# A change to a kernel

A Trainium2 kernel in Tile. Each change is traced through the code before it is run; then its result is given, and at the end why.

## The inputs

From the reference program:

~~~python
D_MODEL = 1024
BATCH = 1
SEQ = 2048
DEPTH = 1
GLA_HEADS = 4
GLA_V_W = D_MODEL // 2
GLA_DV = GLA_V_W // GLA_HEADS
GLA_DK = GLA_DV // 2
GLA_QK_W = GLA_HEADS * GLA_DK
GLA_GATE_RANK = 16
GLA_LOGIT_NORM = 16.0
GLA_CHUNK = 64
RWKV_HEAD = 64
RWKV_W = D_MODEL // 2
RWKV_HEADS = RWKV_W // RWKV_HEAD
RWKV_DECAY_LORA = 64
RWKV_AAA_LORA = 64
RWKV_GATE_LORA = 128
RWKV_GN_EPS = RWKV_HEAD * 1e-5
GLA_SPLITS = (GLA_QK_W, GLA_QK_W, GLA_V_W, GLA_V_W, GLA_GATE_RANK, GLA_GATE_RANK)
RWKV_SPLITS = (RWKV_W, RWKV_W, RWKV_W, RWKV_DECAY_LORA, RWKV_AAA_LORA, RWKV_GATE_LORA)
GLA_PROJ_W = sum(GLA_SPLITS)
RWKV_PROJ_W = sum(RWKV_SPLITS)
GATE_PROJ_W = 2 * D_MODEL
N_PROJ = GLA_PROJ_W + RWKV_PROJ_W + GATE_PROJ_W
D_FF = ((8 * D_MODEL // 3) + 63) // 64 * 64
CONV_W = 3
NORM_EPS = 1e-6
HEAD_NORM_EPS = 1e-5
kernel_name = "bidir_gla_rwkv7_gated_hybrid"
~~~

The reference program's inputs, by name, type and shape:

~~~text
x: float32 [1, 2048, 1024]
norm1_g: float32 [1, 1024]
w_in: float32 [1, 1024, 5408]
gla_wa2_f: float32 [1, 16, 256]
gla_ba_f: float32 [1, 256]
gla_wa2_b: float32 [1, 16, 256]
gla_ba_b: float32 [1, 256]
gla_norm_g: float32 [1, 512]
gla_proj: float32 [1, 512, 1024]
rwkv_mu_prev: float32 [1, 1792]
rwkv_mu_next: float32 [1, 1792]
rwkv_w0_f: float32 [1, 512]
rwkv_w2_f: float32 [1, 64, 512]
rwkv_w0_b: float32 [1, 512]
rwkv_w2_b: float32 [1, 64, 512]
rwkv_a0: float32 [1, 512]
rwkv_a2: float32 [1, 64, 512]
rwkv_g2: float32 [1, 128, 512]
rwkv_k_k: float32 [1, 512]
rwkv_k_a: float32 [1, 512]
rwkv_r_k: float32 [1, 8, 64]
rwkv_ln_w: float32 [1, 512]
rwkv_ln_b: float32 [1, 512]
rwkv_proj: float32 [1, 512, 1024]
w_out: float32 [1, 1024, 1024]
norm2_g: float32 [1, 1024]
ffn_up: float32 [1, 1024, 5504]
ffn_conv_w: float32 [1, 3, 5504]
ffn_conv_b: float32 [1, 5504]
ffn_down: float32 [1, 2752, 1024]
norm_f_g: float32 [1024]
~~~

## The kernel

This version passes the check below. Parts that the changes do not touch are left out, as marked.

~~~python
from contextlib import ExitStack
import numpy as np
import concourse.bass as bass
import concourse.tile as tile
from concourse import mybir
F32 = mybir.dt.float32
F32R = mybir.dt.float32r
U32 = mybir.dt.uint32
I32 = mybir.dt.int32
BF16 = mybir.dt.bfloat16
LNEXP = "natural_log_exp_and_others"
AF = mybir.ActivationFunctionType
ALU = mybir.AluOpType
AX = mybir.AxisListType
PSUM = bass.MemoryType.PSUM
DRAM = bass.MemoryType.DRAM
P = 128
T = 2048
D = 1024
NB = 4
BT = 512
KT = 8
NTT = 16
DFF = 2752
NFT = 43
NAT = 22
NORM_EPS = 1e-6
HEAD_EPS = 1e-5
GN_EPS = 64e-5
KAPPA = 0.6065306597126334
PAIRS = ((0, 2), (1, 3), (4, 6), (5, 7))
RW = 1568
GT = 3360
# ... lines 34 to 50 left out
def _up_tiles():
    ar = np.arange
    t = []
    for i in range(21):
        t.append(ar(i * 128, i * 128 + 128))
        t.append(ar(DFF + i * 128, DFF + i * 128 + 128))
    t.append(np.concatenate([ar(2688, 2752), ar(DFF + 2688, DFF + 2752)]))
    return t
_VEC = {}
def _vec_layout():
    if _VEC:
        return _VEC
    n = 0
    for name, w in (("ba", 4), ("gng", 4), ("mp", 14), ("mn", 14), ("w0f", 4), ("w0b", 4), ("a0", 4), ("kk", 4),
                    ("ka", 4), ("rk", 4), ("lnw", 4), ("lnb", 4), ("cw0", 43), ("cw1", 43), ("cw2", 43), ("cb", 43)):
        _VEC[name] = (n, w)
        n += w
    _VEC["_n"] = n
    return _VEC
# ... lines 70 to 85 left out
def _pack(inputs):
# ... lines 87 to 117 left out
    L = _vec_layout()
    v = np.zeros((128, L["_n"]), np.float32)
    def put(name, m):
        o, wd = L[name]
        v[:, o:o + wd] = m
# ... lines 123 to 143 left out
def _body(tc, A, out, dump=None, upto=99):
    nc = tc.nc
    L = _vec_layout()
    sync = nc.sync
    base = ExitStack()
    def pool(stack, name, bufs=1, space=None, **kw):
        if space is None:
            return stack.enter_context(tc.tile_pool(name=name, bufs=bufs, **kw))
        return stack.enter_context(tc.tile_pool(name=name, bufs=bufs, space=space, **kw))
    dr = pool(base, "dr", space=DRAM)
    def scratch(name, shape):
        return dr.tile(shape, F32, name=name, tag=name)
# ... lines 156 to 164 left out
    d_bk = scratch("d_bk", [2, 128, 32, 4, 2, 64])
# ... lines 166 to 168 left out
    d_n = scratch("d_n", [8, 8, 128, 4, 64])
# ... lines 170 to 176 left out
    def cload(name, shape, dt=F32, key=None):
        t = const.tile(shape, dt, name=name)
        sync.dma_start(out=t, in_=A[key or name])
        return t
    ident = cload("ident", [128, 128], key="c_ident")
    vec = cload("vec", [128, L["_n"]], key="vec")
    def vc(name, i=0, rows=slice(0, 128)):
        o = L[name][0] + i
        return vec[rows, o:o + 1]
    bones = cload("bones", [128, 128], key="c_bones")
    gall = const.tile([128, 2, 32, 4], F32, name="gall")
    eps_ln = const.tile([128, 1], F32, name="eps_ln")
# ... lines 189 to 192 left out
    def split(hi, lo, src, lo_eng=None, hi_eng=None):
        (hi_eng or nc.scalar.copy)(out=hi, in_=src)
        (lo_eng or nc.vector).tensor_tensor(out=lo, in0=src, in1=hi.bitcast(F32), op=ALU.subtract)
    def load_w(src):
        raw = wp.tile([128, 1024], F32, name="wraw", tag="wraw", bufs=1)
        sync.dma_start(out=raw, in_=src)
        hi = wp.tile([128, 8, 128], F32R, name="whi", tag="whi", bufs=2)
        lo = wp.tile([128, 8, 128], F32R, name="wlo", tag="wlo", bufs=2)
        split(hi.rearrange("p a b -> p (a b)"), lo.rearrange("p a b -> p (a b)"), raw, lo_eng=nc.gpsimd)
        return hi, lo
    def mm3(ps, terms):
        n = len(terms)
        for ph in range(3):
            for i, (wh, wl, xh, xl) in enumerate(terms):
                nc.tensor.matmul(ps, (wh, wh, wl)[ph], (xh, xl, xh)[ph], start=(ph == 0 and i == 0), stop=(ph == 2 and i == n - 1))
    def rstd_of(pool_, ss, n, width, eps, tag):
        v = pool_.tile([128, width], F32, name=tag + "v", tag=tag + "v", bufs=2)
        nc.vector.tensor_scalar(out=v, in0=ss, scalar1=1.0 / n, scalar2=eps, op0=ALU.mult, op1=ALU.add)
        r = pool_.tile([128, width], F32, name=tag + "r", tag=tag + "r", bufs=2)
        t = pool_.tile([128, width], F32, name=tag + "t", tag=tag + "t", bufs=2)
# ... lines 213 to 215 left out
        for _ in range(3):
# ... lines 217 to 220 left out
    def norm(pool_, xt, gbc, tag):
        ss = pool_.tile([128, 2], F32, name=tag + "ss", tag=tag + "ss", bufs=2)
        for i in range(2):
            junk = ev.tile([128, 512], F32, name="ev", tag="ev")
            nc.scalar.activation(out=junk, in_=xt[:, i * 512:(i + 1) * 512], func=AF.Square, accum_out=ss[:, i:i + 1])
        nc.vector.tensor_tensor(out=ss[:, 0:1], in0=ss[:, 0:1], in1=ss[:, 1:2], op=ALU.add)
        r = rstd_of(pool_, ss[:, 0:1], D, 1, NORM_EPS, tag)
        nc.vector.scalar_tensor_tensor(out=xt, in0=xt, scalar=r, in1=gbc, op0=ALU.mult, op1=ALU.mult)
        return xt
    def norm_T(pool_, ps_pool, xt, gbc, hi, lo, c0, tag):
        xs = norm(pool_, xt, gbc, tag)
        for hf in range(2):
            pt = ps_pool.tile([128, 4, 128], F32, name=tag + "pt", tag=tag + "pt", bufs=2)
            for k in range(4):
                nc.tensor.transpose(pt[:, k, :], xs[:, (hf * 4 + k) * 128:(hf * 4 + k + 1) * 128], ident)
            oh = hi[:, hf * 4:hf * 4 + 4, c0:c0 + 128]
            ol = lo[:, hf * 4:hf * 4 + 4, c0:c0 + 128]
            nc.scalar.copy(out=oh, in_=pt)
            nc.vector.tensor_tensor(out=ol, in0=pt, in1=oh.bitcast(F32), op=ALU.subtract)
    s_h = ExitStack()
    hp = pool(s_h, "hp")
    hhi = [hp.tile([128, KT, BT], F32R, name=f"hhi{b}") for b in range(NB)]
    hlo = [hp.tile([128, KT, BT], F32R, name=f"hlo{b}") for b in range(NB)]
# ... lines 244 to 249 left out
    g1 = e0.tile([128, D], F32, name="g1")
    wvh = e0.tile([128, KT, 512], F32R, name="wvh")
    wvl = e0.tile([128, KT, 512], F32R, name="wvl")
    def load_wv():
        for k in range(0, KT, 2):
            raw = wp.tile([128, 1024], F32, name="wraw", tag="wraw", bufs=1)
            sync.dma_start(out=raw.rearrange("p (a b) -> p a b", a=2), in_=A["wv"][:, k:k + 2, :])
            split(wvh[:, k:k + 2, :].rearrange("p a b -> p (a b)"), wvl[:, k:k + 2, :].rearrange("p a b -> p (a b)"), raw, lo_eng=nc.gpsimd)
    def v_gemm(tt):
        b, sl = tt // 4, slice((tt % 4) * 128, (tt % 4) * 128 + 128)
        ps = pg.tile([128, 512], F32, name="pg", tag="pg")
        mm3(ps, [(hhi[b][:, k, sl], hlo[b][:, k, sl], wvh[:, k, :], wvl[:, k, :]) for k in range(KT)])
        o = ev.tile([128, 512], F32, name="ev", tag="ev")
        nc.scalar.copy(out=o, in_=ps)
        sync.dma_start(out=d_vg[tt * 128:(tt + 1) * 128, :], in_=o)
    for tt in range(NTT):
        xt = e0.tile([128, D], F32, name="xt", tag="xt", bufs=2)
# ... lines 267 to 277 left out
    def prefetch(src):
        if src is not None and src not in wq:
            wq[src] = load_w(A[src[0]][src[1]])
    def in_tile(m, dst, scale=None, silu=False, nxt=None):
        prefetch(("win", m))
        wh, wl = wq.pop(("win", m))
        for b in range(NB):
            if b == 1:
                prefetch(nxt)
            ps = pg.tile([128, 512], F32, name="pg", tag="pg")
            mm3(ps, [(wh[:, k, :], wl[:, k, :], hhi[b][:, k, :], hlo[b][:, k, :]) for k in range(KT)])
            o = ev.tile([128, 512], F32, name="ev", tag="ev")
# ... lines 290 to 298 left out
    raw = wp.tile([128, 1024], F32, name="wraw", tag="wraw", bufs=1)
    rv = raw[:, 0:256].rearrange("p (a b) -> p a b", a=8)
    sync.dma_start(out=rv, in_=A["waf"])
    whi = wp.tile([128, 8, 128], F32R, name="whi", tag="whi", bufs=2)
    nc.scalar.copy(out=whi[:, :, 0:32], in_=rv)
    nc.vector.tensor_tensor(out=whi[:, :, 32:64], in0=rv, in1=whi[:, :, 0:32].bitcast(F32), op=ALU.subtract)
    for b in range(NB):
        ps = pg.tile([128, 512], F32, name="pg", tag="pg")
# ... lines 307 to 309 left out
        o = ev.tile([128, 512], F32, name="ev", tag="ev")
        nc.scalar.copy(out=o[0:64, :], in_=ps[0:64, :])
# ... lines 312 to 315 left out
    gscan = gp.tile([128, 512], mybir.dt.bfloat16, name="gscan")
# ... lines 317 to 320 left out
    glow = gp.tile([128, 128], U32, name="glow")
    sync.dma_start(out=glow, in_=A["c_glow"])
    gdiag = gp.tile([128, 128], F32, name="gdiag")
    sync.dma_start(out=gdiag, in_=A["c_gdiag"])
    wa2 = gp.tile([64, 4, 128], F32, name="wa2")
    sync.dma_start(out=wa2, in_=A["wa2"])
    dec = gp.tile([128, 4, 16], F32, name="dec")
    b4 = [128, 4, 128]
    v4 = lambda t: t.rearrange("p (a b) -> p a b", a=4)
    def gla():
        for h in range(4):
            hs = dict(h=h)
            hs["qe"] = gp.tile([128, T], F32, name="qe", tag="qe")
            hs["comb"] = gp.tile([128, T], F32, name="comb", tag="comb")
            hs["S"] = S = gp.tile([128, 16, 128], F32, name="S", tag="S")
# ... lines 336 to 359 left out
    def gla_load(hs, b):
# ... lines 361 to 365 left out
        af = gp.tile([64, 512], F32, name="af", tag="af", bufs=1)
        sync.dma_start(out=af, in_=d_af[:, ts])
        q2 = gp.tile([128, 512], F32, name="q2", tag="q2", bufs=2)
        k2 = gp.tile([128, 512], F32, name="k2", tag="k2", bufs=2)
# ... lines 370 to 372 left out
        v = gp.tile([128, 4, 128], F32, name="v", tag="v", bufs=1)
        sync.dma_start(out=v, in_=d_vg[ts, h * 128:h * 128 + 128].rearrange("(c p) v -> p c v", p=128))
        return dict(af=af, q2=q2, k2=k2, v=v)
    def gla_gate(hs, b, cur):
# ... lines 377 to 379 left out
        z = gs.tile([128, 512], F32, name="z", tag="z")
        nc.tensor.matmul(z, wa2[:, h, :], af, start=True, stop=True)
        t1 = gp.tile([128, 512], F32, name="t1", tag="t1", bufs=2)
        la = gp.tile([128, 512], F32, name="la", tag="la", bufs=2)
# ... lines 384 to 391 left out
        rf = gp.tile([128, 3, 4], F32, name="rf", tag="rf", bufs=2)
# ... lines 393 to 398 left out
        ex = gp.tile([128, 3, 4], F32, name="ex", tag="ex", bufs=2)
# ... lines 400 to 408 left out
    def gla_scores(hs, b, cur):
        la, t1, k2 = cur["la"], cur["t1"], cur["k2"]
        ts = slice(b * BT, (b + 1) * BT)
        paf = gs.tile([128, 4, 128], F32, name="paf", tag="paf")
        pab = gs.tile([128, 4, 128], F32, name="pab", tag="pab")
        pkt = gs.tile([128, 4, 128], F32, name="pkt", tag="pkt")
# ... lines 415 to 420 left out
        nc.scalar.copy(out=v4(cb), in_=paf)
        nc.vector.copy_predicated(v4(cb), glow.unsqueeze(1).to_broadcast(b4), pab)
        nc.gpsimd.tensor_tensor(out=v4(cb), in0=v4(cb), in1=gdiag.unsqueeze(1).to_broadcast(b4), op=ALU.mult)
        kdt = gp.tile([128, 4, 128], F32, name="kdt", tag="kdt", bufs=1)
        nc.scalar.copy(out=kdt, in_=pkt)
        cur["kdt"] = kdt
    def gla_kv(hs, b, cur):
        h, S = hs["h"], hs["S"]
        kdt, v = cur["kdt"], cur["v"]
        pkv = gs.tile([128, 4, 128], F32, name="pkv", tag="pkv")
        for c in range(4):
            nc.tensor.matmul(pkv[:, c, :], kdt[:, c, :], v[:, c, :], start=True, stop=True)
        for c in range(4):
            n = b * 4 + c
            if n < 15:
                nc.vector.scalar_tensor_tensor(out=S[0:64, n + 1, :], in0=S[0:64, n, :], scalar=dec[0:64, h, n:n + 1], in1=pkv[0:64, c, :], op0=ALU.mult, op1=ALU.add)
        lo = 1 if b == 0 else 0
        nc.scalar.copy(out=S[64:128, b * 4 + lo - 1:b * 4 + 3, :], in_=pkv[64:128, lo:4, :])
    def gla_back(hs):
        h, S = hs["h"], hs["S"]
        for n in range(14, -1, -1):
            nc.vector.scalar_tensor_tensor(out=S[64:128, n, :], in0=S[64:128, n + 1, :], scalar=dec[64:128, h, n + 1:n + 2], in1=S[64:128, n, :], op0=ALU.mult, op1=ALU.add)
    def gla_out_a(hs, b):
        h, S, comb, qe = hs["h"], hs["S"], hs["comb"], hs["qe"]
        ts = slice(b * BT, (b + 1) * BT)
        v = gp.tile([128, 4, 128], F32, name="v2", tag="q2", bufs=2)
        sync.dma_start(out=v, in_=d_vg[ts, h * 128:h * 128 + 128].rearrange("(c p) v -> p c v", p=128))
        po = gs.tile([128, 4, 128], F32, name="po", tag="pkv")
# ... lines 449 to 452 left out
        o = gp.tile([128, 4, 128], F32, name="o", tag="t1", bufs=2)
        nc.scalar.copy(out=o, in_=po)
        ssum = gp.tile([128, 4], F32, name="ssum", tag="ssum", bufs=2)
        sq = gp.tile([128, 128], F32, name="sq", tag="kdt", bufs=1)
# ... lines 457 to 461 left out
    def gla_out_b(hs, b, o):
        h = hs["h"]
        ts = slice(b * BT, (b + 1) * BT)
        og = gp.tile([128, 512], F32, name="og", tag="k2", bufs=2)
        sync.dma_start(out=og, in_=d_gla[4 + h, :, ts])
        pt = gs.tile([128, 4, 128], F32, name="pot", tag="pkt")
        for c in range(4):
            nc.tensor.transpose(pt[:, c, :], o[:, c, :], ident)
        oo = gp.tile([128, 512], F32, name="oo", tag="la", bufs=2)
        nc.vector.scalar_tensor_tensor(out=oo, in0=pt.rearrange("p a b -> p (a b)"), scalar=vc("gng", h), in1=og, op0=ALU.mult, op1=ALU.mult)
        sync.dma_start(out=d_oa[h, :, ts], in_=oo)
    class Weave:
        def __init__(self):
            self.side = None
        def start(self, gen, ctx=None):
            self.side, self.ctx = gen, ctx
# ... lines 478 to 490 left out
        def main(self, gen):
            for _ in gen:
                self.step()
        def drain(self):
            while self.step():
                pass
    wv = Weave()
    order = [4, 5, 6, 7, 0, 1, 2, 3] + [8 + m for m in range(14)] + [22 + m for m in range(16)]
    def proj(i):
        m = order[i]
        nxt = ("win", order[i + 1]) if i + 1 < len(order) else None
        if m < 8:
            wv.main(in_tile(m, d_gla[m], scale=0.125 if m in (0, 2) else None, silu=m >= 4, nxt=nxt))
        elif m < 22:
            wv.main(in_tile(m, d_rw[m - 8], nxt=nxt))
        else:
            wv.main(in_tile(m, d_gate[m - 22], nxt=nxt))
# ... lines 508 to 521 left out
    lora = rp.tile([128, 2, 512], F32, name="lora")
    sync.dma_start(out=lora, in_=A["lora"])
    g2 = rp.tile([128, 512], F32, name="g2")
    sync.dma_start(out=g2, in_=A["g2"])
    rscan = rp.tile([128, 8, 65], BF16, name="rscan")
    nc.gpsimd.memset(rscan, 1.0)
    nc.gpsimd.memset(rscan[:, :, 0:1], 0.0)
    m0 = rp.tile([128, 14], F32, name="m0")
# ... lines 530 to 533 left out
    ka1 = rp.tile([128, 4], F32, name="ka1")
    nc.vector.tensor_scalar(out=ka1, in0=vec[:, oka:oka + 4], scalar1=-1.0, scalar2=1.0, op0=ALU.mult, op1=ALU.add)
    v8 = lambda t: t.rearrange("p (a b) -> p a b", a=8)
    def shifted(i, b, tag):
        pl_ = rp.tile([128, 514], F32, name="pl", tag="pl", bufs=2)
# ... lines 539 to 545 left out
        st = rp.tile([128, 512], F32, name=tag, tag=tag)
# ... lines 547 to 550 left out
    def rwkv_shared(b):
        ts = slice(b * BT, (b + 1) * BT)
        st = shifted(0, b, "sr")
        gl = shifted(1, b, "sk")
        last = nc.scalar.activation(out=gl, in_=gl, func=AF.Sigmoid)
        with tc.issue_after(last.ins):
            last = nc.scalar.activation(out=st[0:64, :], in_=st[0:64, :], func=AF.Tanh)
        sync.dma_start(out=d_twal[:, ts], in_=st)
        sync.dma_start(out=d_gls[:, ts], in_=gl)
        return last
    def rwkv_prep(p, b):
# ... lines 562 to 564 left out
        twal = rp.tile([128, 512], F32, name="twal", tag="twal")
        gls = rp.tile([128, 512], F32, name="gls", tag="gls")
# ... lines 567 to 572 left out
        last = act_tail[0]
        for d in range(2):
            pw = rs.tile([128, 512], F32, name="pw", tag="pw", bufs=2)
            nc.tensor.matmul(pw, lora[0:64, d, pc], twal[0:64, :], start=True, stop=True)
            sig = rp.tile([128, 8, 65], F32, name=f"sig{d}", tag=f"sig{d}")
# ... lines 578 to 581 left out
        pw = rs.tile([128, 512], F32, name="pw", tag="pw", bufs=2)
        nc.tensor.matmul(pw, lora[64:128, 0, pc], twal[64:128, :], start=True, stop=True)
        at = rp.tile([128, 512], F32, name="at", tag="at")
# ... lines 585 to 590 left out
        tmp = rp.tile([128, 512], F32, name="tmp", tag="tmp")
        kk = rp.tile([128, 512], F32, name="kkt", tag="kkt")
        nc.scalar.activation(out=tmp, in_=sk, func=AF.Square, scale=vc("kk", p))
        pn = rs.tile([128, 512], F32, name="pn", tag="pn", bufs=2)
        nc.tensor.matmul(pn, bones, tmp, start=True, stop=True)
# ... lines 596 to 600 left out
        kp = rp.tile([128, 512], F32, name="kp", tag="kp")
# ... lines 602 to 604 left out
        for d in range(2):
            sig = sg[d]
            cx = rp.tile([128, 8, 65], F32, name=f"cx{d}", tag=f"cx{d}")
# ... lines 608 to 614 left out
            ar = rp.tile([128, 8, 2, 64], F32, name="arbk", tag="arbk", bufs=3)
# ... lines 616 to 618 left out
            bk = rp.tile([128, 8, 2, 64], F32, name="arbk", tag="arbk", bufs=3)
# ... lines 620 to 626 left out
        pn = rs.tile([128, 512], F32, name="pn", tag="pn", bufs=2)
        nc.tensor.matmul(pn, g2[:, pc], gls, start=True, stop=True)
        o = ev.tile([128, 512], F32, name="ev", tag="ev")
        nc.scalar.copy(out=o, in_=pn)
# ... lines 631 to 633 left out
        nc.scalar.copy(out=v8(tmp), in_=v8(sv)[:, :, ::-1])
        for d, sx in enumerate((sv, tmp)):
            pv = rs.tile([128, 4, 128], F32, name="pv", tag="pv")
            for c in range(4):
                nc.tensor.transpose(pv[:, c, :], sx[:, c * 128:c * 128 + 128], ident)
            o = ev.tile([128, 512], F32, name="ev", tag="ev")
            nc.scalar.copy(out=o, in_=pv.rearrange("p a b -> p (a b)"))
            sync.dma_start(out=d_vt[d, ts, pc].rearrange("(c q) e -> q c e", q=128), in_=o.rearrange("p (a b) -> p a b", a=4))
        yield
        nc.vector.scalar_tensor_tensor(out=sr, in0=sr, scalar=vc("rk", p), in1=kp, op0=ALU.mult, op1=ALU.mult)
        pn = rs.tile([128, 512], F32, name="pn", tag="pn", bufs=2)
        nc.tensor.matmul(pn, bones, sr, start=True, stop=True)
        o = ev.tile([128, 512], F32, name="ev", tag="ev")
        nc.vector.tensor_tensor(out=o, in0=pn, in1=sv, op=ALU.mult)
# ... lines 648 to 650 left out
    def prep():
        for b in range(NB):
            act_tail[0] = rwkv_shared(b)
            yield
        for p in range(4):
            for b in range(NB):
                yield from rwkv_prep(p, b)
    act_tail = [pl]
    wv.start(prep())
# ... lines 660 to 667 left out
    s3 = ExitStack()
    cp = pool(s3, "cp", reuse_waits="tile")
    cq = pool(s3, "cq", space=PSUM)
    LA = 7
    mk = [cp.tile([128, 128], F32, name=f"mk{d}") for d in range(2)]
    sync.dma_start(out=mk[0], in_=A["c_mf"])
    sync.dma_start(out=mk[1], in_=A["c_mb"])
    TT = [cp.tile([128, 8, 4, 64], F32, name=f"TT{i}") for i in range(2)]
    for t in TT:
        nc.gpsimd.memset(t[32:64, :, :, 0:32], 0.0)
        nc.gpsimd.memset(t[96:128, :, :, 0:32], 0.0)
    qs = {}
    EV = (slice(0, 64), slice(64, 128))
    def chunk_of(s, d):
        return s if d == 0 else 31 - s
    def load_ops(s, d):
        c = chunk_of(s, d)
        Lt = cp.tile([128, 2, 4, 128], F32, name="Lt", tag="Lt", bufs=2 * LA + 3)
        sync.dma_start(out=Lt[0:64, 0], in_=d_ar[d, 0:64, c])
        sync.dma_start(out=Lt[64:128, 1], in_=d_ar[d, 64:128, c])
        bk = cp.tile([128, 4, 2, 64], F32, name="bk", tag="bk", bufs=3)
        sync.dma_start(out=bk, in_=d_bk[d, :, c])
        return Lt, bk
    def scores(s, d):
        Lt, bk = load_ops(s, d)
        Q = cp.tile([128, 4, 128], F32, name="Q", tag="Q", bufs=2 * (LA + 1))
        qs[(s, d)] = (Lt, Q)
        mb_ = mk[d].unsqueeze(1).to_broadcast([128, 4, 128])
        ps = [cq.tile([128, 4, 128], F32, name="psc", tag="psc", bufs=4) for _ in range(2)]
        for p in range(4):
            for e in range(2):
                nc.tensor.matmul(ps[e][:, p, :], bk[EV[e], p].rearrange("p a b -> p (a b)"), Lt[EV[e], e, p, :], start=True, stop=True)
        for e in range(2):
            rb, rk_ = EV[e], EV[1 - e]
            nc.vector.tensor_tensor(out=Q[rb], in0=ps[e][rb], in1=mb_[rb], op=ALU.mult)
            nc.scalar.copy(out=Lt[rk_, e], in_=ps[e][rk_])
            nc.gpsimd.tensor_tensor(out=Lt[rk_, e], in0=Lt[rk_, e], in1=mb_[rk_], op=ALU.mult)
        sync.dma_start(out=d_n[s // 4, (s % 4) * 2 + d], in_=Q[:, :, 0:64])
    bkq = {}
    def transp(s, d):
        bj = cp.tile([128, 4, 2, 64], F32, name="bj", tag="bj", bufs=2)
        sync.dma_start(out=bj, in_=d_bk[d, :, chunk_of(s, d)])
        bkt = cp.tile([128, 4, 128], F32, name="bkt", tag="bkt", bufs=4)
        pt = cq.tile([128, 4, 128], F32, name="ptr", tag="ptr")
        for p in range(4):
            nc.tensor.transpose(pt[:, p, :], bj[:, p].rearrange("p a b -> p (a b)"), ident)
        nc.scalar.copy(out=bkt, in_=pt)
        bkq[(s, d)] = bkt
    def invert(n):
        X = cp.tile([128, 32, 32], F32, name="XX", tag="XX")
        for e in range(2):
            for k in range(2):
                r0 = (e * 2 + k) * 32
                src = d_n[n, :, e * 64 + k * 32:e * 64 + k * 32 + 32, :, k * 32:k * 32 + 32]
                for sd in range(8):
                    sync.dma_start(out=X[r0 + sd * 4:r0 + sd * 4 + 4], in_=src[sd].rearrange("j p i -> p j i"))
        yield
        yield
        tm = cp.tile([128, 32, 32], F32, name="tm", tag="tm")
        for j in range(30, 0, -1):
            w = 31 - j
            o = tm[:, 0:j, 0:w]
            nc.vector.tensor_tensor(out=o, in0=X[:, 0:j, j:j + 1].to_broadcast([128, j, w]), in1=X[:, j:j + 1, j + 1:32].to_broadcast([128, j, w]), op=ALU.mult)
            nc.vector.tensor_tensor(out=X[:, 0:j, j + 1:32], in0=X[:, 0:j, j + 1:32], in1=o, op=ALU.add)
            if j % 3 == 0:
                yield
        nc.vector.memset(X.rearrange("p a b -> p (a b)")[:, 0:1024:33], 1.0)
        sync.dma_start(out=d_x[n, :, 0, :], in_=X.rearrange("p a b -> p (a b)"))
        nc.scalar.copy(out=tm, in_=X.rearrange("p a b -> p b a"))
        sync.dma_start(out=d_x[n, :, 1, :], in_=tm.rearrange("p a b -> p (a b)"))
        tt = TT[n % 2]
        xt = cp.tile([128, 32, 32], F32, name="XT", tag="tm")
        for e in range(2):
            for k in range(2):
                r0 = (e * 2 + k) * 32
                sync.dma_start(out=tt[e * 64 + k * 32:e * 64 + k * 32 + 32, :, :, k * 32:k * 32 + 32].rearrange("r a b c -> r (a b) c"),
                               in_=d_x[n, r0:r0 + 32, 0, :].rearrange("u (r c) -> r u c", r=32))
            sync.dma_start(out=xt[e * 64:e * 64 + 32], in_=d_x[n, e * 64:e * 64 + 32, 1, :].rearrange("u (r c) -> r u c", r=32))
        for _ in range(3):
            yield
        for hf in range(2):
            pz = cq.tile([128, 16, 32], F32, name="pz", tag="ptr")
            for u in range(16):
                sd, p = hf * 4 + u // 4, u % 4
                Q = qs[(n * 4 + sd // 2, sd % 2)][1]
                for e in range(2):
                    a0 = e * 64
                    nc.tensor.matmul(pz[a0 + 32:a0 + 64, u, :], Q[a0:a0 + 32, p, 32:64], xt[a0:a0 + 32, sd * 4 + p, :], start=True, stop=True)
            zs = cp.tile([128, 16, 32], F32, name="zs", tag="zs")
            nc.scalar.copy(out=zs[32:64], in_=pz[32:64])
            nc.vector.tensor_copy(out=zs[96:128], in_=pz[96:128])
            yield
            px = cq.tile([128, 16, 32], F32, name="px", tag="ptr")
            for u in range(16):
                sd, p = hf * 4 + u // 4, u % 4
                for e in range(2):
                    a0 = e * 64
                    nc.tensor.matmul(px[a0:a0 + 32, u, :], zs[a0 + 32:a0 + 64, u, :], tt[a0 + 32:a0 + 64, sd, p, 32:64], start=True, stop=True)
            for e in range(2):
                a0 = e * 64
                (nc.scalar.copy if e else nc.vector.tensor_copy)(
                    out=tt[a0:a0 + 32, hf * 4:hf * 4 + 4, :, 32:64], in_=px[a0:a0 + 32].rearrange("r (a b) c -> r a b c", a=4))
            yield
    def load_v(s, d):
        c = chunk_of(s, d)
        XU = cp.tile([128, 2, 2, 4, 64], F32, name="XU", tag=f"XU{d}", bufs=2)
        src = d_vt[d, c * 64:c * 64 + 64, :].rearrange("t (p e v) -> t e p v", p=4, e=2)
        for i in range(2):
            sync.dma_start(out=XU[64:128, i, 0], in_=src[:, 0])
            sync.dma_start(out=XU[0:64, i, 1], in_=src[:, 1])
        return XU
    nxt = [None, None]
    cur = [None, None]
    def st_W(s, d):
        Lt, Q = qs.pop((s, d))
        tt = TT[(s // 4) % 2][:, (s % 4) * 2 + d]
        XU = nxt[d]
        X, U = XU[:, 0], XU[:, 1]
        pw = cq.tile([128, 4, 64], F32, name="pw", tag=f"pc{d}")
        for p in range(4):
            for e in range(2):
                nc.tensor.matmul(pw[EV[e], p, :], Lt[:, e, p, 0:64], X[:, e, p, :], start=True, stop=True)
        W = cp.tile([128, 4, 64], F32, name="W", tag="W", bufs=2)
        nc.scalar.copy(out=W, in_=pw)
        cur[d] = (Lt, Q, tt, X, U, W)
    def st_U(s, d):
        Lt, Q, tt, X, U, W = cur[d]
        pu = cq.tile([128, 4, 64], F32, name="pu", tag=f"pc{d}")
        for p in range(4):
            for e in range(2):
                nc.tensor.matmul(pu[EV[e], p, :], tt[EV[e], p, :], W[EV[e], p, :], start=True, stop=True)
        nc.vector.tensor_copy(out=U[0:64, 0], in_=pu[0:64])
        nc.scalar.copy(out=U[64:128, 1], in_=pu[64:128])
    def st_S(s, d):
        Lt, Q, tt, X, U, W = cur[d]
        bkt = bkq.pop((s, d))
        c = chunk_of(s, d)
        pS = cq.tile([128, 4, 64], F32, name="pS", tag=f"pc{d}")
        for p in range(4):
            for e in range(2):
                nc.tensor.matmul(pS[EV[e], p, :], bkt[:, p, EV[e]], U[:, e, p, :], start=True, stop=True)
        X2 = nxt[d][:, 0]
        tmp = cp.tile([128, 4, 64], F32, name="stmp", tag="stmp", bufs=2)
        gb = gall[:, d, c, :].unsqueeze(2).to_broadcast([128, 4, 64])
        for e in range(2):
            nc.vector.tensor_tensor(out=tmp[EV[e]], in0=pS[EV[e]], in1=X[EV[e], e], op=ALU.add)
            nc.vector.tensor_tensor(out=X2[EV[e], e], in0=tmp[EV[e]], in1=gb[EV[e]], op=ALU.mult)
    def st_Y(s, d):
        Lt, Q, tt, X, U, W = cur[d]
        py = cq.tile([128, 4, 64], F32, name="py", tag="py")
        for p in range(4):
            for e in range(2):
                nc.tensor.matmul(py[EV[e], p, :], Lt[:, e, p, 64:128], X[:, e, p, :], start=True, stop=False)
            for e in range(2):
                nc.tensor.matmul(py[EV[e], p, :], Q[EV[e], p, 64:128], U[EV[e], e, p, :], start=False, stop=True)
        ys = cp.tile([128, 4, 64], F32, name="ys", tag="ys", bufs=2)
        nc.scalar.copy(out=ys, in_=py)
        sync.dma_start(out=d_y[d, chunk_of(s, d)], in_=ys.rearrange("p a b -> p (a b)"))
    def gn_out(tt):
        ya = cp.tile([128, 2, 4, 64], F32, name="ya", tag="ya")
        yb = cp.tile([128, 2, 4, 64], F32, name="yb", tag="yb")
        sync.dma_start(out=ya.rearrange("p a b c -> p a (b c)"), in_=d_y[0, 2 * tt:2 * tt + 2].rearrange("c p f -> p c f"))
        sync.dma_start(out=yb.rearrange("p a b c -> p a (b c)"), in_=d_y[1, 2 * tt:2 * tt + 2].rearrange("c p f -> p c f"))
        bon = cp.tile([128, 4, 128], F32, name="bon", tag="bon")
        gg = cp.tile([128, 4, 128], F32, name="gg", tag="gg")
        tsl = slice(tt * 128, tt * 128 + 128)
        sync.dma_start(out=bon, in_=d_bon[:, tsl].rearrange("(a p) t -> p a t", p=128))
        sync.dma_start(out=gg, in_=d_g[:, tsl].rearrange("(a p) t -> p a t", p=128))
        yield
        y8 = ya.rearrange("p a b c -> p (a b) c")
        nc.gpsimd.tensor_tensor(out=ya, in0=ya, in1=yb, op=ALU.add)
        mu = cp.tile([128, 8], F32, name="mu", tag="mu", bufs=2)
        yield
        nc.vector.tensor_reduce(out=mu, in_=y8, axis=AX.X, op=ALU.add)
        nc.vector.tensor_scalar(out=mu, in0=mu, scalar1=1.0 / 64, scalar2=None, op0=ALU.mult)
        nc.vector.tensor_tensor(out=y8, in0=y8, in1=mu.unsqueeze(2).to_broadcast([128, 8, 64]), op=ALU.subtract)
        sq = cp.tile([128, 8, 64], F32, name="ysq", tag="yb")
        nc.scalar.activation(out=sq, in_=y8, func=AF.Square)
        yield
        nc.vector.tensor_reduce(out=mu, in_=sq, axis=AX.X, op=ALU.add)
        r = rstd_of(cp, mu, 64, 8, GN_EPS, "rn")
        nc.gpsimd.tensor_tensor(out=y8, in0=y8, in1=r.unsqueeze(2).to_broadcast([128, 8, 64]), op=ALU.mult)
        yield
        yield
        pt = cq.tile([128, 2, 2, 2, 64], F32, name="pty", tag="ptr")
        for c in range(2):
            for q in range(2):
                nc.tensor.transpose(pt[:, c, q].rearrange("p a b -> p (a b)"), ya[:, c, 2 * q:2 * q + 2, :].rearrange("p a b -> p (a b)"), ident)
        o = cp.tile([128, 4, 128], F32, name="oB", tag="yb")
        for q in range(2):
            for e in range(2):
                i = 2 * q + e
                nc.scalar.activation(out=o[:, i, :].rearrange("p (c t) -> p c t", c=2), in_=pt[:, :, q, e, :], func=AF.Identity, scale=vc("lnw", i), bias=vc("lnb", i))
        nc.gpsimd.tensor_tensor(out=o, in0=o, in1=bon, op=ALU.add)
        nc.gpsimd.tensor_tensor(out=o, in0=o, in1=gg, op=ALU.mult)
        sync.dma_start(out=d_ob[:, :, tsl], in_=o)
        yield
    def chain(*gens):
        for g in gens:
            yield from g
    class Slots:
        def __init__(self):
            self.gens = []
        def add(self, g):
            self.gens.append(g)
        def tick(self):
            for g in list(self.gens):
                if next(g, "end") == "end":
                    self.gens.remove(g)
    sl = Slots()
    for d in range(2):
        XU = load_v(0, d)
        for e in range(2):
            nc.gpsimd.memset(XU[EV[e], 0, e], 0.0)
        nxt[d] = XU
    inv0 = invert(0)
    for s in range(LA):
        for d in range(2):
            scores(s, d)
            if s >= 4:
                for _ in range(4):
                    next(inv0, None)
    for _ in inv0:
        pass
    for d in range(2):
        transp(0, d)
    gq = None
    for s in range(32):
        if s >= 17 and s % 2 == 0:
            sl.add(chain(gn_out(s // 2 - 1), gn_out((32 - s) // 2)))
        la = s + LA
        def tick(n=1):
            for _ in range(n):
                sl.tick()
        for d in range(2):
            st_W(s, d)
        if la < 32:
            scores(la, 0)
        tick(1)
        for d in range(2):
            if s < 31:
                nxt[d] = load_v(s + 1, d)
            st_U(s, d)
        if s < 31:
            transp(s + 1, 0)
        tick(2)
        if s < 31:
            for d in range(2):
                st_S(s, d)
        if la < 32:
            scores(la, 1)
        tick(1)
        st_Y(s, 0)
        if s < 31:
            transp(s + 1, 1)
        tick(1)
        st_Y(s, 1)
        if s % 4 == 0 and s < 28:
            sl.add(invert(s // 4 + 1))
        tick(1)
    sl.add(chain(gn_out(15), gn_out(0)))
    while sl.gens:
        sl.tick()
# ... lines 931 to 938 left out
    for i in range(2):
        lst = []
        for b in range(NB):
            hi = ap_.tile([128, 4, BT], F32R, name=f"bh{i}{b}")
            lo = ap_.tile([128, 4, BT], F32R, name=f"bl{i}{b}")
            for k in range(4):
                r_ = ap_.tile([128, BT], F32, name="braw", tag="braw", bufs=3)
                sync.dma_start(out=r_, in_=(d_ob[:, k, b * BT:(b + 1) * BT] if i else d_oa[k, :, b * BT:(b + 1) * BT]))
                split(hi[:, k, :], lo[:, k, :], r_)
            lst.append((hi, lo))
        br.append(lst)
    for m in range(8):
        wh, wl = load_w(A["wproj"][m])
        for b in range(NB):
            ts = slice(b * BT, (b + 1) * BT)
            tl = []
            for i in range(2):
                gt = ap_.tile([128, BT], F32, name="gt", tag="gt", bufs=6)
                sync.dma_start(out=gt, in_=d_gate[2 * m + i, :, ts])
                nc.scalar.activation(out=gt, in_=gt, func=AF.Sigmoid)
                ps = pg.tile([128, 512], F32, name="pg", tag="pg")
# ... lines 960 to 963 left out
            o = ev.tile([128, 512], F32, name="ev", tag="ev")
            nc.gpsimd.tensor_tensor(out=o, in0=tl[0], in1=tl[1], op=ALU.add)
            sync.dma_start(out=d_m[m, :, ts], in_=o)
    s4.close()
# ... lines 968 to 972 left out
    hhi = [h2p.tile([128, KT, BT], F32R, name=f"h2hi{b}") for b in range(3)]
    hlo = [h2p.tile([128, KT, BT], F32R, name=f"h2lo{b}") for b in range(3)]
# ... lines 975 to 980 left out
    g2b = op_.tile([128, D], F32, name="g2b")
    sync.dma_start(out=g2b, in_=A["gn"][1:2, :].to_broadcast([128, D]))
    woh = op_.tile([128, KT, D], F32R, name="woh")
    wol = op_.tile([128, KT, D], F32R, name="wol")
    for k in range(KT):
        raw = wp.tile([128, 1024], F32, name="wraw", tag="wraw", bufs=1)
        sync.dma_start(out=raw, in_=A["wout"][:, k, :])
        split(woh[:, k, :], wol[:, k, :], raw, lo_eng=nc.gpsimd)
    for tt in range(NTT):
        tsl = slice(tt * 128, tt * 128 + 128)
        mr = wp.tile([128, 1024], F32, name="wraw", tag="wraw", bufs=1)
        sync.dma_start(out=mr.rearrange("p (k t) -> p k t", k=KT), in_=d_m[:, :, tsl].rearrange("k p t -> p k t"))
        mh = wp.tile([128, 8, 128], F32R, name="whi", tag="whi", bufs=2)
        ml = wp.tile([128, 8, 128], F32R, name="wlo", tag="wlo", bufs=2)
        split(mh.rearrange("p a b -> p (a b)"), ml.rearrange("p a b -> p (a b)"), mr)
        xt = op_.tile([128, D], F32, name="xt2", tag="xt2", bufs=2)
        sync.dma_start(out=xt, in_=A["x"][tsl, :])
        for hf in range(2):
            ps = pg.tile([128, 512], F32, name="pg", tag="pg")
# ... lines 1000 to 1007 left out
    hhi.append(h2q.tile([128, KT, BT], F32R, name="h2hi3"))
    hlo.append(h2q.tile([128, KT, BT], F32R, name="h2lo3"))
    s6 = ExitStack()
    fp = pool(s6, "fp", reuse_waits="tile")
    g2c = fp.tile([128, D], F32, name="g2c")
    sync.dma_start(out=g2c, in_=A["gn"][1:2, :].to_broadcast([128, D]))
    for tt in range(12, 16):
        xt = fp.tile([128, D], F32, name="xt3", tag="xt3", bufs=2)
# ... lines 1016 to 1020 left out
    def up_tile(m, emit):
        wh, wl = load_w(A["wup"][m])
        u = fp.tile([128, T + 2], F32, name="u", tag="u", bufs=2)
        nc.gpsimd.memset(u[:, 0:1], 0.0)
        nc.gpsimd.memset(u[:, T + 1:T + 2], 0.0)
        def conv(b):
            t0 = b * BT
            c = fp.tile([128, BT], F32, name="cv", tag="cv", bufs=8)
            nc.scalar.activation(out=c, in_=u[:, t0 + 1:t0 + 1 + BT], func=AF.Identity, scale=vc("cw1", m), bias=vc("cb", m))
            nc.vector.scalar_tensor_tensor(out=c, in0=u[:, t0:t0 + BT], scalar=vc("cw0", m), in1=c, op0=ALU.mult, op1=ALU.add)
            nc.vector.scalar_tensor_tensor(out=c, in0=u[:, t0 + 2:t0 + 2 + BT], scalar=vc("cw2", m), in1=c, op0=ALU.mult, op1=ALU.add)
            emit(b, c)
        for b in range(NB):
            ps = pg.tile([128, 512], F32, name="pg", tag="pg")
# ... lines 1035 to 1041 left out
    def emit_gate(b, c):
        nc.scalar.activation(out=c, in_=c, func=AF.Silu)
        gates[b] = c
    for i in range(21):
        def emit_val(b, c, i=i):
            nc.vector.tensor_tensor(out=c, in0=c, in1=gates.pop(b), op=ALU.mult)
            sync.dma_start(out=d_act[i, :, b * BT:(b + 1) * BT], in_=c)
        up_tile(2 * i, emit_gate)
        up_tile(2 * i + 1, emit_val)
    def emit_last(b, c):
        ts = slice(b * BT, (b + 1) * BT)
        vm = fp.tile([128, BT], F32, name="cv", tag="cv", bufs=8)
        sync.dma_start(out=vm[0:64, :], in_=c[64:128, :])
        nc.scalar.activation(out=c[0:64, :], in_=c[0:64, :], func=AF.Silu)
        nc.vector.tensor_tensor(out=vm[0:64, :], in0=vm[0:64, :], in1=c[0:64, :], op=ALU.mult)
        sync.dma_start(out=d_act[21, 0:64, ts], in_=vm[0:64, :])
        sync.dma_start(out=d_act[21, 64:128, ts], in_=vm[0:64, :])
# ... lines 1059 to 1070 left out
    for k in range(NAT):
        lo = wd.tile([128, D], F32R, name=f"wdl{k}")
        hi = wd.tile([128, D], F32R, name=f"wdh{k}")
        for i in range(2):
            cs = slice(i * 512, i * 512 + 512)
            r_ = fd.tile([128, 512], F32, name="raw", tag="raw", bufs=6)
# ... lines 1077 to 1080 left out
    gf = fd.tile([128, D], F32, name="gf")
    sync.dma_start(out=gf, in_=A["gn"][2:3, :].to_broadcast([128, D]))
    for tt in range(NTT):
        tsl = slice(tt * 128, tt * 128 + 128)
        xt = fd.tile([128, D], F32, name="xt4", tag="xt4", bufs=1)
        sync.dma_start(out=xt, in_=d_x1[tsl, :])
        ps = [pd.tile([128, 512], F32, name=f"pd{i}", tag=f"pd{i}", bufs=4) for i in range(2)]
        for k0 in range(0, NAT, 4):
            kn = min(4, NAT - k0)
            ra = fd.tile([128, 4, 128], F32, name="raw", tag="raw", bufs=6)
            ah = fd.tile([128, 4, 128], F32R, name="ah", tag="ah", bufs=2)
            al = fd.tile([128, 4, 128], F32R, name="al", tag="al", bufs=2)
# ... lines 1093 to 1112 left out
        ss = fd.tile([128, 2], F32, name="fss", tag="fss", bufs=2)
        for i in range(2):
            junk = fd.tile([128, 512], F32, name="raw", tag="raw", bufs=6)
# ... lines 1116 to 1122 left out
def finish(l):
    if l["dump"] is not None:
        for n, o in l["dump"].items():
            l["nc"].sync.dma_start(out=o, in_=l[n][0:o.shape[0]])
    for n in ("s5", "s4", "s3", "s_t", "s_pg", "s_h2", "s_h", "s_wp", "base"):
        if n in l:
            l[n].close()
_OUT = ((1, T, D), "float32")
def kernel(**inputs):
# ... lines 1132 to 1135 left out
    A = {}
    for n, a in arrays.items():
        A[n] = nc.dram_tensor(n, a.shape, mybir.dt.from_np(a.dtype), kind="ExternalInput").ap()
    out = nc.dram_tensor("out", (T, D), F32, kind="ExternalOutput").ap()
# ... lines 1140 to 1144 left out
~~~

## The check

Each version is built for the chip and then run in the instruction-level simulator with its race detector on. The run must end, and the outputs must be finite and agree with the reference within bounds. A version can fail by a data race, a semaphore race, a deadlock, NaN or inf, wrong values, a read of memory that it has not written, or a refusal by the build. The simulator fills memory that was never written with NaN and refuses most reads of bytes that still belong to an earlier tile. Tile gives a tile its slot at its first write; tiles of one tag take their slots in the order in which the code first writes them, while other ready work may be reordered; a deadlock over slots is found when the kernel is built.

## Change 1, to the kernel above

~~~diff
--- before.py
+++ after.py
@@ -688,31 +688,41 @@
         bk = cp.tile([128, 4, 2, 64], F32, name="bk", tag="bk", bufs=3)
         sync.dma_start(out=bk, in_=d_bk[d, :, c])
         return Lt, bk
-    def scores(s, d):
+    def sc_mm(s, d):
         Lt, bk = load_ops(s, d)
         Q = cp.tile([128, 4, 128], F32, name="Q", tag="Q", bufs=2 * (LA + 1))
         qs[(s, d)] = (Lt, Q)
-        mb_ = mk[d].unsqueeze(1).to_broadcast([128, 4, 128])
         ps = [cq.tile([128, 4, 128], F32, name="psc", tag="psc", bufs=4) for _ in range(2)]
         for p in range(4):
             for e in range(2):
                 nc.tensor.matmul(ps[e][:, p, :], bk[EV[e], p].rearrange("p a b -> p (a b)"), Lt[EV[e], e, p, :], start=True, stop=True)
-        for e in range(2):
-            rb, rk_ = EV[e], EV[1 - e]
-            nc.vector.tensor_tensor(out=Q[rb], in0=ps[e][rb], in1=mb_[rb], op=ALU.mult)
-            nc.scalar.copy(out=Lt[rk_, e], in_=ps[e][rk_])
-            nc.gpsimd.tensor_tensor(out=Lt[rk_, e], in0=Lt[rk_, e], in1=mb_[rk_], op=ALU.mult)
-        sync.dma_start(out=d_n[s // 4, (s % 4) * 2 + d], in_=Q[:, :, 0:64])
+        return s, d, Lt, Q, ps
+    def sc_ev(c, e):
+        s, d, Lt, Q, ps = c
+        mb_ = mk[d].unsqueeze(1).to_broadcast([128, 4, 128])
+        rb, rk_ = EV[e], EV[1 - e]
+        nc.vector.tensor_tensor(out=Q[rb], in0=ps[e][rb], in1=mb_[rb], op=ALU.mult)
+        nc.scalar.copy(out=Lt[rk_, e], in_=ps[e][rk_])
+        nc.gpsimd.tensor_tensor(out=Lt[rk_, e], in0=Lt[rk_, e], in1=mb_[rk_], op=ALU.mult)
+        if e == 1:
+            sync.dma_start(out=d_n[s // 4, (s % 4) * 2 + d], in_=Q[:, :, 0:64])
     bkq = {}
-    def transp(s, d):
+    def load_bj(s, d):
+        c = chunk_of(s, d)
         bj = cp.tile([128, 4, 2, 64], F32, name="bj", tag="bj", bufs=2)
-        sync.dma_start(out=bj, in_=d_bk[d, :, chunk_of(s, d)])
+        sync.dma_start(out=bj, in_=d_bk[d, :, c])
+        b3 = bj.rearrange("p a b c -> p a (b c)")
+        nc.gpsimd.tensor_tensor(out=b3, in0=b3, in1=gall[:, d, c, :].unsqueeze(2).to_broadcast([128, 4, 128]), op=ALU.mult)
+        return bj
+    def tr_mm(s, d, bj):
         bkt = cp.tile([128, 4, 128], F32, name="bkt", tag="bkt", bufs=4)
         pt = cq.tile([128, 4, 128], F32, name="ptr", tag="ptr")
         for p in range(4):
             nc.tensor.transpose(pt[:, p, :], bj[:, p].rearrange("p a b -> p (a b)"), ident)
-        nc.scalar.copy(out=bkt, in_=pt)
         bkq[(s, d)] = bkt
+        return pt
+    def tr_ev(s, d, pt):
+        nc.scalar.copy(out=bkq[(s, d)], in_=pt)
     def invert(n):
         X = cp.tile([128, 32, 32], F32, name="XX", tag="XX")
         for e in range(2):
@@ -722,14 +732,13 @@
                 for sd in range(8):
                     sync.dma_start(out=X[r0 + sd * 4:r0 + sd * 4 + 4], in_=src[sd].rearrange("j p i -> p j i"))
         yield
-        yield
         tm = cp.tile([128, 32, 32], F32, name="tm", tag="tm")
         for j in range(30, 0, -1):
             w = 31 - j
             o = tm[:, 0:j, 0:w]
             nc.vector.tensor_tensor(out=o, in0=X[:, 0:j, j:j + 1].to_broadcast([128, j, w]), in1=X[:, j:j + 1, j + 1:32].to_broadcast([128, j, w]), op=ALU.mult)
             nc.vector.tensor_tensor(out=X[:, 0:j, j + 1:32], in0=X[:, 0:j, j + 1:32], in1=o, op=ALU.add)
-            if j % 3 == 0:
+            if j % 5 == 1 and j > 1:
                 yield
         nc.vector.memset(X.rearrange("p a b -> p (a b)")[:, 0:1024:33], 1.0)
         sync.dma_start(out=d_x[n, :, 0, :], in_=X.rearrange("p a b -> p (a b)"))
@@ -743,8 +752,8 @@
                 sync.dma_start(out=tt[e * 64 + k * 32:e * 64 + k * 32 + 32, :, :, k * 32:k * 32 + 32].rearrange("r a b c -> r (a b) c"),
                                in_=d_x[n, r0:r0 + 32, 0, :].rearrange("u (r c) -> r u c", r=32))
             sync.dma_start(out=xt[e * 64:e * 64 + 32], in_=d_x[n, e * 64:e * 64 + 32, 1, :].rearrange("u (r c) -> r u c", r=32))
-        for _ in range(3):
-            yield
+        yield
+        yield
         for hf in range(2):
             pz = cq.tile([128, 16, 32], F32, name="pz", tag="ptr")
             for u in range(16):
@@ -789,9 +798,14 @@
                 nc.tensor.matmul(pw[EV[e], p, :], Lt[:, e, p, 0:64], X[:, e, p, :], start=True, stop=True)
         W = cp.tile([128, 4, 64], F32, name="W", tag="W", bufs=2)
         nc.scalar.copy(out=W, in_=pw)
-        cur[d] = (Lt, Q, tt, X, U, W)
+        gX = cp.tile([128, 4, 64], F32, name="gX", tag="gX", bufs=2)
+        if s < 31:
+            gb = gall[:, d, chunk_of(s, d), :].unsqueeze(2).to_broadcast([128, 4, 64])
+            for e in range(2):
+                nc.gpsimd.tensor_tensor(out=gX[EV[e]], in0=X[EV[e], e], in1=gb[EV[e]], op=ALU.mult)
+        cur[d] = (Lt, Q, tt, X, U, W, gX)
     def st_U(s, d):
-        Lt, Q, tt, X, U, W = cur[d]
+        Lt, Q, tt, X, U, W, gX = cur[d]
         pu = cq.tile([128, 4, 64], F32, name="pu", tag=f"pc{d}")
         for p in range(4):
             for e in range(2):
@@ -799,21 +813,17 @@
         nc.vector.tensor_copy(out=U[0:64, 0], in_=pu[0:64])
         nc.scalar.copy(out=U[64:128, 1], in_=pu[64:128])
     def st_S(s, d):
-        Lt, Q, tt, X, U, W = cur[d]
+        Lt, Q, tt, X, U, W, gX = cur[d]
         bkt = bkq.pop((s, d))
-        c = chunk_of(s, d)
         pS = cq.tile([128, 4, 64], F32, name="pS", tag=f"pc{d}")
         for p in range(4):
             for e in range(2):
                 nc.tensor.matmul(pS[EV[e], p, :], bkt[:, p, EV[e]], U[:, e, p, :], start=True, stop=True)
         X2 = nxt[d][:, 0]
-        tmp = cp.tile([128, 4, 64], F32, name="stmp", tag="stmp", bufs=2)
-        gb = gall[:, d, c, :].unsqueeze(2).to_broadcast([128, 4, 64])
         for e in range(2):
-            nc.vector.tensor_tensor(out=tmp[EV[e]], in0=pS[EV[e]], in1=X[EV[e], e], op=ALU.add)
-            nc.vector.tensor_tensor(out=X2[EV[e], e], in0=tmp[EV[e]], in1=gb[EV[e]], op=ALU.mult)
+            nc.vector.tensor_tensor(out=X2[EV[e], e], in0=pS[EV[e]], in1=gX[EV[e]], op=ALU.add)
     def st_Y(s, d):
-        Lt, Q, tt, X, U, W = cur[d]
+        Lt, Q, tt, X, U, W, gX = cur[d]
         py = cq.tile([128, 4, 64], F32, name="py", tag="py")
         for p in range(4):
             for e in range(2):
@@ -883,51 +893,65 @@
     inv0 = invert(0)
     for s in range(LA):
         for d in range(2):
-            scores(s, d)
+            c = sc_mm(s, d)
+            for e in range(2):
+                sc_ev(c, e)
             if s >= 4:
-                for _ in range(4):
+                for _ in range(3):
                     next(inv0, None)
     for _ in inv0:
         pass
     for d in range(2):
-        transp(0, d)
-    gq = None
-    for s in range(32):
-        if s >= 17 and s % 2 == 0:
-            sl.add(chain(gn_out(s // 2 - 1), gn_out((32 - s) // 2)))
-        la = s + LA
-        def tick(n=1):
-            for _ in range(n):
-                sl.tick()
-        for d in range(2):
-            st_W(s, d)
-        if la < 32:
-            scores(la, 0)
-        tick(1)
-        for d in range(2):
-            if s < 31:
-                nxt[d] = load_v(s + 1, d)
-            st_U(s, d)
-        if s < 31:
-            transp(s + 1, 0)
-        tick(2)
-        if s < 31:
-            for d in range(2):
-                st_S(s, d)
-        if la < 32:
-            scores(la, 1)
-        tick(1)
-        st_Y(s, 0)
-        if s < 31:
-            transp(s + 1, 1)
-        tick(1)
-        st_Y(s, 1)
-        if s % 4 == 0 and s < 28:
-            sl.add(invert(s // 4 + 1))
-        tick(1)
-    sl.add(chain(gn_out(15), gn_out(0)))
-    while sl.gens:
-        sl.tick()
+        tr_ev(0, d, tr_mm(0, d, load_bj(0, d)))
+    ORDERED = {mybir.EngineType.PE, mybir.EngineType.Activation, mybir.EngineType.DVE, mybir.EngineType.Pool}
+    with tc.manual_schedule(engines=ORDERED):
+        wz = cp.tile([128, 512], F32R, name="wz")
+        nc.vector.tensor_copy(out=wz, in_=TT[0][:, 0:2].rearrange("p s a b -> p (s a b)"))
+        pz_ = cq.tile([128, 512], F32, name="pzz", tag="py")
+        for _ in range(30):
+            nc.tensor.matmul(pz_, wz[:, 0:128], wz, start=True, stop=True)
+        for s in range(32):
+            la = s + LA
+            last = s == 31
+            st_W(s, 0)
+            st_W(s, 1)
+            sl.tick()
+            c = [None, None]
+            bjs = [None, None] if last else [load_bj(s + 1, d) for d in range(2)]
+            if la < 32:
+                c[0] = sc_mm(la, 0)
+                sc_ev(c[0], 0)
+            if not last:
+                pt = tr_mm(s + 1, 0, bjs[0])
+                for d in range(2):
+                    nxt[d] = load_v(s + 1, d)
+            st_U(s, 0)
+            st_U(s, 1)
+            if c[0]:
+                sc_ev(c[0], 1)
+            if not last:
+                tr_ev(s + 1, 0, pt)
+            sl.tick()
+            if la < 32:
+                c[1] = sc_mm(la, 1)
+                sc_ev(c[1], 0)
+            if not last:
+                pt = tr_mm(s + 1, 1, bjs[1])
+                st_S(s, 0)
+                st_S(s, 1)
+            if c[1]:
+                sc_ev(c[1], 1)
+            if not last:
+                tr_ev(s + 1, 1, pt)
+            sl.tick()
+            st_Y(s, 0)
+            st_Y(s, 1)
+            if s % 4 == 0 and s < 28:
+                sl.add(invert(s // 4 + 1))
+            sl.tick()
+    for i in range(NTT):
+        for _ in gn_out(i):
+            pass
     s3.close()
     if upto < 4:
         return finish(locals())
~~~

### Trace

1. The hunks, in order.
 - `scores` is split into `sc_mm` (tags Lt, bk, Q, psc) and `sc_ev(c, e)`.
 - `transp` becomes `load_bj` (now a Pool multiply of bj by `gall`), `tr_mm` (bkt, PSUM tag ptr) and `tr_ev`.
 - `invert` has fewer yields.
 - `st_W` gains `gX` (tag gX, 2 slots), skipped at s = 31. `st_S` loses stmp and the multiply by `gb`.
 - The main loop is reordered inside `tc.manual_schedule(engines=ORDERED)`, preceded by `wz` and 30 matmuls into `pzz` (tag py).
 - All `gn_out` calls move after the loop.

2. Algebra of the state update. The old result is (pS + X)·g per partition and p, with g = `gall[:, d, c, :]`. The new one is pS' + gX with `gX = X·gb`. Does scaling bj scale pS in the same way? bj is [128 (e,k), p, 128]. Its transpose puts (e,k) on the free axis of bkt, and `bkt[:, p, EV[e]]` as stationary operand makes (e,k) the output partition. So multiplying bj by gall[partition, d, c, p] multiplies pS[partition, p, :] by the same number. The chunk is `chunk_of(s, d)` in both `load_bj` and `st_W`; `load_bj(s + 1, d)` serves `st_S(s + 1, d)`. The scores use a separate `bk` tile, loaded unscaled. The values agree up to rounding.

3. Who writes X before gX reads it? `X[EV[e], e]` is XU[0:64,0,0] and XU[64:128,0,1]. At s = 0 the memset on `XU[EV[e], 0, e]` wrote them; later `st_S(s-1)` writes `X2[EV[e], e]`. `load_v` fills only the other halves. `nxt[d]` is replaced after both st_W calls and before st_S, so `X2` is the next step's tile. At s = 31 gX has no writer, but st_S is skipped and st_U and st_Y only unpack the name, so nothing reads it.

4. New operand legality. Pool's multiplies use bj, gall, X and gX, all in SBUF; no PSUM operand reaches Pool. `st_S`'s add has one PSUM input (pS) and one SBUF input at the same start partition, within the Trainium skill's PSUM page limit of one PSUM tensor input to a VectorE instruction. `wz` is 2·4·64 = 512 columns; `pzz` is 512 fp32, exactly one 2 KiB bank.

5. Is all of TT[0] written before `wz` reads it? Rows 32:64 and 96:128, columns 0:32 come from the memsets. The diagonal blocks come from the d_x DMAs, and rows a0:a0+32, columns 32:64 from px. `for _ in inv0: pass` exhausts invert(0) first. So no NaN enters; pzz is never read, and py later begins with start=True.

6. PSUM count: psc 4, ptr 1, pc0 1, pc1 1, py 1 = 8 banks, unchanged.

7. Slots in fixed engine order: does any new tile come first in code before the last access of the tile it replaces?
 - psc: sc_mm(la,0) takes two. `sc_ev(c[0], 0)` and `sc_ev(c[0], 1)` both precede `sc_mm(la, 1)`, whose two are evacuated before the next step.
 - ptr: tr_mm(s+1,0) writes it; tr_ev reads it before the second `sl.tick()`, and no tick lies between. The d = 1 pair likewise ends before the third tick. Each pz or px is copied out before its yield.
 - Lt: steps s to s+7, two each, is 16 of 17. Q: 16 of 16; step s's pair ends in st_Y(s), before the next sc_ev.
 - bkt: at most (s,0), (s,1), (s+1,0), (s+1,1) = 4 of 4. bj: two per step, used in the same step. gX and W: two per step.
 - XU{d}: load_v(s+1) needs XU of s-1, finished in st_Y(s-1).
 - pc0 and pc1: pw, pu, pS, each read before the next matmul. py: pzz before py(0), and each ys copy precedes the next.
 No backward wait appears; DMAs on sync depend only on earlier code.

8. Invert timing. Yields: one after the load, then j = 26, 21, 16, 11, 6 (five), two after the xt loads, four in the halves: 12. Call 7 finishes the j loop and issues the d_x and TT DMAs; call 8 is empty; calls 9 to 12 are pz, px, pz, px; call 13 ends. There are four ticks a step. invert(n+1), added at s = 4n before the last tick, gets call 1 there, calls 2–5 in step 4n+1, 6–9 in 4n+2, 10–13 in 4n+3. Its last `qs[...]` read is call 11, before st_W(4n+4) pops it. Middle trip: added at s = 12 for n = 4, it needs scores of 16 to 19; la = 19 is issued in that step, with `d_n` written in `sc_ev(c[1], 1)` before the add. The last is added at s = 24 and ends in step 27. The generator list is empty after the loop, so dropping the `while sl.gens` loop loses nothing.

9. TT reuse: call 7 for n+1 overwrites the tile of n-1, last read in st_U(4n-1). XX and tm: invert(n) is finished before n+1 begins. In the prologue, 3·6 = 18 calls start at s = 4, after d_n[0] is complete; 18 covers 13.

10. sc_ev order on Q: e = 0 writes rows 0:64, e = 1 rows 64:128, and the d_n DMA is under `if e == 1`. Both halves are written before any read. Lt's masked halves are complete 7 steps before use.

11. gn_out: `range(NTT)` is 0 to 15, once each, after every st_Y, so d_y is complete. Tags yb, ysq and oB are taken one after another.

12. Names: `c` and `last` are rebound in _body, while the inner functions have their own. `c[0]` is None or a non-empty tuple, so the tests hold.

13. Space: wz adds 2 KiB, gX adds 2, stmp gives back 2; net 2 KiB. cp is around 176 KiB, but which outer pools remain open is in lines left out, so no total can be formed.

14. Semaphores are all generated by Tile, and no manual increment appears. The Trainium skill does not say how `manual_schedule` behaves; the printed order contains no cycle.

15. Weighing. No certain fault was found. The riskiest new access is the late Q read in invert against `qs.pop` in st_W, closed by the 13-tick count; next is the in-place scaling of bj, closed by the transpose algebra. Residual risks are the 2 KiB of SBUF, the never-written gX tile at s = 31 and the manual schedule itself. The forecast is a pass.

Verdict before the run: it passes the check (chance of passing: 80 in 100).

### Result

The version passed the check.

## Why change 1 passed

A near version produced NaN or inf:

~~~text
NonfiniteError: d_ob_73 has 65536 nan elements, 100%
~~~

From that version to this one:

~~~diff
--- before.py
+++ after.py
@@ -950,4 +950,7 @@
                 sl.add(invert(s // 4 + 1))
             sl.tick()
+    for i in range(NTT):
+        for _ in gn_out(i):
+            pass
     s3.close()
     if upto < 4:
~~~

The easiest place to break was the output of this stage. The change deletes every old source of `gn_out`: the `sl.add(chain(gn_out(s // 2 - 1), gn_out((32 - s) // 2)))` inside the loop and the final `chain(gn_out(15), gn_out(0))`. The only printed writer of `d_ob` is the DMA `out=d_ob[:, :, tsl]` inside `gn_out`.

`for i in range(NTT):` with `for _ in gn_out(i):` restores it. It makes 16 calls, each covering 128 of the 2048 time columns and each run to exhaustion. They stand after every `st_Y`, so both directions of `d_y` are written, and before `s3.close()`.

The near version lacks just these lines. There the later load of `d_ob[:, k, b * BT:(b + 1) * BT]` into `braw` meets memory that was never written, which the simulator fills with NaN. The 65536 elements equal 128 × 512, likely one such load, and 100% fits a tensor with no writer at all. The deciding rule, NaN for unwritten memory, comes from the check's description; the message agrees.

The other risk, invert's reads of Q, holds by the tick count: call 11 falls in the third step after the add, before the `qs.pop` of `st_W` in the next.

On a chip. No chip run of this version is shown, and a pass in the simulator leaves that open.

The trace in hindsight. The forecast was right. Step 11 decided it: `range(NTT)` gives 0 to 15, once each, after all `st_Y`. Step 15 ranked the Q read and the bj scaling above this loop, though the near version broke at the loop.

One false wording, step 11: "Tags yb, ysq and oB". There is one tag, `yb`; `ysq` and `oB` are names of tiles under it.

Recounted and holding: 12 yields and 13 calls, four ticks a step, 18 prologue calls, 16 of 17 Lt slots, 8 PSUM banks, net 2 KiB.

Step 13 rested on left-out outer pools, and step 14 on unknown `manual_schedule` behaviour. The pass settles, for the build and simulator, the space, the unwritten `gX` at s = 31 and the schedule.

To carry over. When a change moves a generator stage out of an interleaved loop and deletes its old calls, list every index the new calls cover. Check that they write the whole DRAM scratch before its first later read.
